# A change to a kernel

A Trainium2 kernel in raw Bass. Each change is traced through the code before it is run; then its result is given, and at the end why.

## The inputs

From the reference program:

~~~python
D_MODEL = 2048
BATCH = 1
SEQ = 256
DEPTH = 1
H_A = 8
DQK_A = 128
DV_A = 256
D_A = H_A * DV_A
QK_A = H_A * DQK_A
CHUNK = 64
CONV_K = 4
H_B = 16
D_NOPE = 128
D_ROPE = 64
D_HQK = D_NOPE + D_ROPE
D_VB = 128
D_B = H_B * D_VB
Q_LORA = 512
KV_LORA = 512
Q_BLOCK = 128
ROPE_THETA = 10000.0
EPS = 1e-6
NEG_INF = -1e30
SPLIT_SIZES = (QK_A, QK_A, D_A, D_A, H_A, H_A, D_A, Q_LORA, KV_LORA, D_ROPE, D_B, D_MODEL, D_MODEL)
N_IN = sum(SPLIT_SIZES)
MIX_WIDTH = D_MODEL
FOURIER_WIDTH = MIX_WIDTH // 2
N_FOURIER_GROUPS = 4
FOURIER_GROUP_DIM = FOURIER_WIDTH // N_FOURIER_GROUPS
ATTN_WIDTH = MIX_WIDTH - FOURIER_WIDTH
HEAD_DIM = 128
N_HEADS = ATTN_WIDTH // HEAD_DIM
WINDOW_DILATIONS = ((128, 1), (512, 4), (2048, 16))
D_FF = 4 * D_MODEL
IN_WIDTH = FOURIER_WIDTH + 3 * ATTN_WIDTH
RMS_EPS = 1e-6
_drawn_inputs = setup_inputs
def setup_inputs(seed=0):
    out = dict(first_inputs(seed))
    for name, value in second_inputs(seed + 1).items():
        if name != "x":
            out[name + "_2"] = value
    return out
def setup_inputs(seed=0):
    import zlib
    import numpy as np
    out = dict(_drawn_inputs(seed))
    spreads = {}
    factors = {'norm_g': 6.729,
     'mlstm_norm_g': 31.607,
     'q_lat_g': 8.0,
     'kv_lat_g': 8.0,
     'q_norm_g': 8.0,
     'k_norm_g': 8.0,
     'norm_mix_g_2': 19.491,
     'norm_mlp_g_2': 19.856,
     'norm_final_g_2': 7.493}
    for name, (base, spread) in spreads.items():
        noise = np.random.default_rng([zlib.crc32(name.encode()), seed]).standard_normal(out[name].shape)
        drawn = base * np.exp(spread * noise) if base else spread * noise
        out[name] = __import__('jax').numpy.asarray(drawn.astype(out[name].dtype))
    for name, factor in factors.items():
        out[name] = (out[name] * factor).astype(out[name].dtype)
    return out
~~~

## The kernel

This version passes the check below. Parts that the changes do not touch are left out, as marked.

~~~python
import concourse.bass as bass
from concourse import mybir
from contextlib import ExitStack, contextmanager
import numpy as np
P = 128
TOK, TT = 256, 2
D = 2048
KT = D // P
CW = 512
H_A, DK_A, DV_A = 8, 128, 256
H_B, D_NOPE, D_ROPE, D_HQK = 16, 128, 64, 192
H_2, HD_2 = 8, 128
# ... lines 13 to 62 left out
CONSTS = {}
PARAMS = {}
def _columns(table, names):
    at = 0
    for name, n in names:
        table[name] = slice(at, at + n)
        at += n
    return at
N_CONSTS = _columns(CONSTS, [("ident", 128), ("attn_mask", 384), ("ml_mask", 256)])
# ... lines 72 to 84 left out
    for g, at in enumerate(((8, 0), (9, 0), (13, 0), (13, 1), (14, 0), (14, 1), (14, 3), (14, 4))):
# ... lines 86 to 89 left out
class Tally:
    def __init__(self):
        self.n, self.reg, self.step = 0, None, 0
    def add(self, k=1):
        self.n += k
    def at(self, ahead=0):
        v = self.n + ahead
        return v if self.reg is None else self.reg * self.step + v
    def cycle(self, period):
        v = self.n // period + 1
        return v if self.reg is None else self.reg * (self.step // period) + v
# ... lines 101 to 110 left out
def build(nc, stream, x_in, consts_in, early_in, params_in, pos_in, dft_in, alibi_in, fg_in, wf_in, z_store, ga_store, gb_store,
# ... lines 112 to 116 left out
    with ctx:
# ... lines 118 to 127 left out
        qk_t = place("qk_t", [P, 2 * H_A, TOK], f32, 112)
        v_a = place("v_a", [P, TT, H_A, DV_A + 1], f32, 128)
# ... lines 130 to 134 left out
        qn_t = place("qn_t", [P, H_B, TOK], f32, 112)
        kn_t = place("kn_t", [P, H_B, TOK], f32, 128)
        yb = place("yb", [P, TT, D], f32, 144.25)
        qr_t = place("qr_t", [P, H_B // 2, TOK], f32, 160.25)
        kr_t = place("kr_t", [P, H_B // 2, TOK], f32, 168.25)
# ... lines 140 to 193 left out
        at = 192.25
        cst = place("cst", [P, N_CONSTS], f32, at)
        at += N_CONSTS * 4 / K
        par = place("par", [P, N_PARAMS], f32, at)
        at += N_PARAMS * 4 / K
        at = -(-at * K // 32) * 32 / K
        stg = place("stg", [P, TT, CW], f32, at)
        stg2 = place("stg2", [P, TT, CW], f32, at + 4)
        at += 8
        x_of["k1"] = x_of["k3"] = stg
        squares_of = {"r0": stg2, "r1": sq_odd, "k0": stg2, "k1": sq_odd, "k2": stg2, "q0": sq_odd, "k3": stg2,
                      "q1": sq_odd, "q2": stg2, "q3": sq_last}
        def little(name, shape, dt=f32):
            nonlocal at
            n = 1
            for s in shape[1:]:
                n *= s
            t = place(name, shape, dt, at)
            at += -(-n * 4 // 32) * 32 / K
            return t
        neg_half = little("neg_half", [P, 32])
        e_warm = little("e_warm", [P, 1])
        kr = little("kr", [P, TT, 64])
        cos = little("cos", [P, TT, 32])
        sin = little("sin", [P, TT, 32])
        m_fin = little("m_fin", [P, TOK])
        a_nat = little("a_nat", [P, TT, 8])
        expm = little("expm", [P, TT, 8])
        pos_i = little("pos_i", [P, TT], i32)
        pos_f = little("pos_f", [P, TT])
        ss1 = little("ss1", [P, TT])
        ms1 = little("ms1", [P, TT])
        inv1 = little("inv1", [P, TT])
        ss_l = little("ss_l", [P, 2, TT])
        ms_l = little("ms_l", [P, 2, TT])
        inv_l = little("inv_l", [P, 2, TT])
        ml_ss = little("ml_ss", [P, TT])
        ml_r = little("ml_r", [P, TT])
        ml_t = little("ml_t", [P, TT])
        ml_ms = little("ml_ms", [P, TT])
        ml_f = little("ml_f", [P, TT])
        ss_kr = little("ss_kr", [P, TT])
        ss_q = little("ss_q", [P, TT, H_B])
        ss_qr = little("ss_qr", [P, TT, H_B])
        inv_q = little("inv_q", [P, TT, H_B])
        ss_k = little("ss_k", [P, TT, 4])
        inv_k = little("inv_k", [P, TT, 4])
        nmax = little("nmax", [P, 2, TT])
        nb = little("nb", [P, 2, TT])
        den = little("den", [P, 2, TT])
        rden = little("rden", [P, TT])
        ss2 = little("ss2", [P, TT, 4])
        inv2 = little("inv2", [P, TT])
        inv3 = little("inv3", [P, TT])
# ... lines 248 to 253 stand in the diff
        proj_all = psum("proj", (P, 4, 512))
        proj = [proj_all[:, i, :] for i in range(4)]
        tbank = [psum(f"tbank{i}") for i in range(2)]
        bank_a = psum("bank_a")
        bank_b = psum("bank_b")
        parts = (tbank + [bank_a, bank_b], proj)
        parts_in = ([bank_a, bank_b] + tbank, proj)
        x_banks = tbank + [proj[2], proj[3], bank_a, bank_b] + tbank
        ident = cst[:, CONSTS["ident"]]
        def w_sums(i):
            if i < 2 * 5:
                return w_sum_vo[:, i % 2, :]
            return (w_sum_z if i < SUMS_IN else w_sum)[:, i % 2, :]
        def par_c(name, i=0):
            s = PARAMS[name]
            return par[:, s.start + i:s.start + i + 1]
        def sem(name):
            return ctx.enter_context(nc.semaphore(name))
        raw_landed = [sem(f"raw_landed{i}") for i in range(RING)]
        w_rounded = sem("w_rounded")
        w_rest = sem("w_rest")
        w_used = sem("w_used")
        proj_read = sem("proj_read")
        t_done = sem("t_done")
        t_hi = sem("t_hi")
        t_by_act = sem("t_by_act")
        t_by_dve = sem("t_by_dve")
        x_ready = [sem(f"x_ready{i}") for i in range(4)]
        ident_ready = sem("ident_ready")
        small_t = sem("small_t")
        cst_ready = sem("cst_ready")
        early_ready = sem("early_ready")
        par_ready = sem("par_ready")
        pos_ready = sem("pos_ready")
        dve_seq = sem("dve_seq")
        act_seq = sem("act_seq")
        pow_asked = sem("pow_asked")
        pow_done = sem("pow_done")
        pool_init = sem("pool_init")
        staged = sem("staged")
        sumsq = sem("sumsq")
        trig_arg = sem("trig_arg")
        trig = sem("trig")
        gate_in = sem("gate_in")
        gate_ln = sem("gate_ln")
        lf_ready = sem("lf_ready")
        f_sum = sem("f_sum")
        a_ready = sem("a_ready")
        a_row = sem("a_row")
        m_row = sem("m_row")
        m_col = sem("m_col")
        m_sum = sem("m_sum")
        m_exp = sem("m_exp")
        conv_done = sem("conv_done")
        conv_sig = sem("conv_sig")
        qk_ready = sem("qk_ready")
        sig = sem("sig")
        gated = sem("gated")
        z_out = sem("z_out")
        z_full = sem("z_full")
        v_ready = sem("v_ready")
        ml_s = sem("ml_s")
        ml_e = sem("ml_e")
        ml_w = sem("ml_w")
        ml_p = sem("ml_p")
        ml_o = sem("ml_o")
        ml_q = sem("ml_q")
        ml_done = sem("ml_done")
# ... lines 322 to 327 stand in the diff
        b_ready = sem("b_ready")
        p_ready = sem("p_ready")
        o_done = sem("o_done")
        o_read = sem("o_read")
        g_in = [sem("ga_in"), sem("gb_in")]
        x_again = sem("x_again")
        res_ready = sem("res_ready")
        alibi_in_s = sem("alibi_in_s")
        dft_in_s = sem("dft_in_s")
        uf_ready = sem("uf_ready")
        f_g = sem("f_g")
        f_ge = sem("f_ge")
        f_r = sem("f_r")
        f_re = sem("f_re")
        f_y = sem("f_y")
        f_hi = sem("f_hi")
        f_lo = sem("f_lo")
        crossed = sem("crossed")
        up_squared = sem("up_squared")
        m_rounded = sem("m_rounded")
        m_rest = sem("m_rest")
        fg_in_s = sem("fg_in_s")
        weighted = sem("weighted")
        tile_done = sem("tile_done")
        w_summed = sem("w_summed")
        ms_summed = sem("ms_summed")
        ms_rounded = sem("ms_rounded")
        ms_rest = sem("ms_rest")
        part_done = sem("part_done")
        part_read = sem("part_read")
        m_copied = sem("m_copied")
        whole_added = sem("whole_added")
        out_ready = sem("out_ready")
        out_ready_act = sem("out_ready_act")
        stored = sem("stored")
        GATED_IN = 2 + 8 + 8
        def wait(eng, s, value):
            if not isinstance(value, int) or value > 0:
                eng.wait_ge(s, value)
        x_v = x_in.rearrange("(t p) d -> p t d", p=P)
        out_v = out.rearrange("(t p) d -> p t d", p=P)
        block = ctx.enter_context(nc.Block())
        @block.sync
        def _(sp):
            ident_cols = CONSTS["ident"]
            sp.dma_start(cst[:, ident_cols], consts_in[:, ident_cols]).then_inc(ident_ready, 16)
            for c in range(4):
                if c == 2:
                    sp.dma_start(raw[:, 0, :], stream[0]).then_inc(raw_landed[0], 16)
                cols = slice(c * CW, (c + 1) * CW)
                sp.dma_start(nat[:, :, cols], x_v[:, :, cols]).then_inc(x_ready[c], 16)
            sp.dma_start(raw[:, 1, :], stream[1]).then_inc(raw_landed[1], 16)
            sp.dma_start(early[:, :], early_in).then_inc(early_ready, 16)
            for u in range(2, RING):
                sp.dma_start(raw[:, u, :], stream[u]).then_inc(raw_landed[u], 16)
            sp.dma_start(cst[:, ident_cols.stop:], consts_in[:, ident_cols.stop:]).then_inc(cst_ready, 16)
            for u in range(RING, UNITS):
                sp.wait_ge(w_rest, FIRST_PIECE[u - RING] + 2)
                sp.dma_start(raw[:, u % RING, :], stream[u]).then_inc(raw_landed[u % RING], 16)
            sp.wait_ge(out_ready, 2)
            sp.dma_start(out_v[:, 0, :], nat[:, 0, :]).then_inc(stored, 16)
            for n, c in ((3, 3), (4, 0)):
                cols = slice(c * CW, (c + 1) * CW)
                sp.wait_ge(out_ready, n)
                sp.dma_start(out_v[:, 1, cols], nat[:, 1, cols]).then_inc(stored, 16)
            sp.wait_ge(stored, 16 * 4)
        @block.gpsimd
        def _(pool):
            pool.dma_start(par[:, :], params_in).then_inc(par_ready, 16)
            pool.dma_start(pos_i[:, :], pos_in).then_inc(pos_ready, 16)
            nc.gpsimd.memset(neg_half[:, :], -0.5).then_inc(pool_init, 1)
            nc.gpsimd.memset(v_a[:, :, :, DV_A:DV_A + 1], 1.0).then_inc(pool_init, 1)
            nc.gpsimd.memset(mrow[:, :, 0:P], 0.0).then_inc(pool_init, 1)
            nc.gpsimd.memset(m_fin[:, :], 0.0).then_inc(pool_init, 1)
            pool.wait_ge(pool_init, 1)
            asked = Tally()
            def power(dst, src, width):
                asked.add()
                pool.wait_ge(pow_asked, asked.at())
                nc.gpsimd.tensor_tensor(dst, src, neg_half[:, 0:width], ALU.pow).then_inc(pow_done, 1)
            flat = lambda ap: ap.rearrange("p a b -> p (a b)")
            power(inv1[:, :], ms1[:, :], TT)
            pool.wait_ge(z_full, 1)
            pool.dma_start(z_store, z1[:, :, :]).then_inc(z_out, 16)
            power(flat(inv_l[:, :, :]), flat(ms_l[:, :, :]), 2 * TT)
            for h in range(4):
                power(ml_f[:, :], ml_ms[:, :], TT)
            pool.wait_ge(z_full, 2)
            pool.dma_start(ga_store, z2[:, :, :]).then_inc(z_out, 16)
            for h in range(4, H_A):
                power(ml_f[:, :], ml_ms[:, :], TT)
# ... lines 419 to 424 stand in the diff
                    power(flat(inv_k[:, :, :]), flat(ss_k[:, :, :]), TT * 4)
                if name[0] == "q":
                    asked.add()
                    pool.wait_ge(pow_asked, asked.at())
                    nc.gpsimd.tensor_tensor(inv_q[:, :, h], ss_q[:, :, h],
                                            neg_half[:, 0:TT * 4].rearrange("p (t h) -> p t h", t=TT),
                                            ALU.pow).then_inc(pow_done, 1)
            pool.wait_ge(w_used, RING + FIRST_PIECE[1 + 4 * 30 + 14])
            for c in range(4):
                cols = slice(c * CW, (c + 1) * CW)
                pool.dma_start(yb[:, :, cols], z_store[:, :, cols]).then_inc(yb_in[c], 16)
            pool.wait_ge(s_done, H_B)
            pool.dma_start(ga[:, :, :], ga_store).then_inc(g_in[0], 16)
            pool.dma_start(gb[:, :, :], gb_store).then_inc(g_in[1], 16)
            pool.wait_ge(w_used, RING + FIRST_PIECE[1 + 4 * 30 + 14 + 4 * 8] + 1)
            pool.dma_start(yb[:, :, :], x_v).then_inc(x_again, 16)
            pool.wait_ge(gated, GATED_IN + 8)
            pool.dma_start(alibi[:, :, :], alibi_in).then_inc(alibi_in_s, 16)
            pool.dma_start(dft[:, :, :], dft_in).then_inc(dft_in_s, 16)
            pool.dma_start(wf[:, :, :, :], wf_in).then_inc(dft_in_s, 16)
            power(inv2[:, :], ms1[:, :], TT)
            power(inv3[:, :], ms1[:, :], TT)
            pool.wait_ge(w_rest, FIRST_PIECE[SUM_UNITS[-1]] + 4)
            pool.dma_start(fg[:, :], fg_in).then_inc(fg_in_s, 16)
            for t in range(TT):
                power(inv4[:, t:t + 1], ms1[:, t:t + 1], 1)
        @block.tensor
        def _(pe):
            piece, chunk, tr = Tally(), Tally(), Tally()
            by_act, by_dve = Tally(), Tally()
            used = {by_act: t_by_act, by_dve: t_by_dve}
            readers = []
            aside = Tally()
            def group(src, by, n=4):
                if len(readers) > 1:
                    pe.wait_ge(used[readers[-2]], readers[-2].at(-1 if readers[-1] is readers[-2] else 0))
                readers.append(by)
                by.add()
                for b in range(n):
                    last = nc.tensor.transpose(tbank[(tr.n - aside.n) % 2][:, b * P:(b + 1) * P], src(b), ident)
                last.then_inc(t_done, 1)
                tr.add()
            asides = []
            def group_aside(src):
                if asides:
                    pe.wait_ge(t_by_dve, asides[-1])
                by_dve.add()
                asides.append(by_dve.n)
                for b in range(4):
                    last = nc.tensor.transpose(bank_b[:, b * P:(b + 1) * P], src(b), ident)
                last.then_inc(t_done, 1)
                tr.add()
                aside.add()
            def from_nat(buf, g):
# ... lines 479 to 547 left out
            def gates_slot(j):
# ... lines 549 to 554 left out
                if j == 2:
                    pe.wait_ge(lf_ready, 1)
                    pe.wait_ge(early_ready, 16)
                    nc.tensor.matmul(bank_a[:, 0:8], tri, lf[:, 0, :], start=True, stop=True)
                    nc.tensor.matmul(bank_a[:, 8:16], ones, lf[:, 0, :], start=True, stop=False)
                    nc.tensor.matmul(bank_a[:, 8:16], tri, lf[:, 1, :], start=False, stop=True).then_inc(f_sum, 1)
# ... lines 561 to 565 left out
                if j == 7:
                    pe.wait_ge(m_row, 1)
                    for t in range(TT):
                        last = nc.tensor.transpose(bank_a[:, 16 + 8 * t:24 + 8 * t], m_fin[0:8, t * P:(t + 1) * P],
                                                   cst[0:8, 0:8])
# ... lines 571 to 583 left out
            def weights(ahead, half):
                s = place_of(piece.n + ahead)
                cols = slice(half * CW, (half + 1) * CW)
                return hi_places[s][:, cols], lo_places[s][:, cols]
            def plain_step(kt, whole, hi, lo, first=False):
                for h in range(2):
                    pe.wait_ge(w_rest, piece.at(1))
                    for t in range(TT):
                        tok = slice(t * P, (t + 1) * P)
# ... lines 593 to 597 left out
            def sum_step(kt, whole, mixed, hi, lo, s_hi, s_lo, rest, first, end):
                t0, t1 = slice(0, P), slice(P, TOK)
# ... lines 600 to 616 left out
            def end_step(kt, whole, hi, lo):
                pe.wait_ge(w_rest, piece.at(2))
                for o in END_ORDER:
                    tok = slice(o // 2 * P, (o // 2 + 1) * P)
# ... lines 621 to 649 left out
            project(a_hi, a_lo, slot=lambda j: stg_slot(j, 4, at=(1, 3)))
            project(a_hi, a_lo)
            for p in range(PAIRS_IN):
                pair_in(p)
            project(a_hi, a_lo, free=(part_read, 5 * (PAIRS_IN - 1) + 1))
            pe.wait_ge(part_read, 5 * PAIRS_IN)
            project(a_hi, a_lo, slot=lambda j: stg_slot(j, 5))
            def mlstm_slot(h):
                def slot(j):
                    if h == 0:
                        stg_slot(j, 6)
                    if j == 1:
                        if h == 0:
                            pe.wait_ge(qk_ready, 8)
                            pe.wait_ge(m_row, 1)
                        wait(pe, ml_done, h)
                        q, k = qk_t[:, h, :], qk_t[:, H_A + h, :]
                        nc.tensor.matmul(bank_a[:, 0:TOK], k[:, 0:P], q, start=True, stop=True)
                        nc.tensor.matmul(bank_a[:, TOK:TOK + P], k[:, P:TOK], q[:, P:TOK], start=True, stop=True)
                        nc.tensor.matmul(bank_b[:, 0:TOK], cst[:, h:h + 1].to_broadcast([P, P]), m_fin[:, :],
                                         start=True, stop=True).then_inc(ml_s, 1)
                    if j == 4:
                        pe.wait_ge(ml_p, h + 1)
                        if h == 0:
                            pe.wait_ge(v_ready, 8)
                            pe.wait_ge(pool_init, 3)
                        pt = stg2[:, 1, 0:384]
                        nc.tensor.matmul(bank_b[:, 0:DV_A + 1], pt[:, 0:P], v_a[:, 0, h, :], start=True, stop=True)
                        nc.tensor.matmul(bank_a[:, 0:DV_A + 1], pt[:, P:2 * P], v_a[:, 0, h, :], start=True, stop=False)
                        nc.tensor.matmul(bank_a[:, 0:DV_A + 1], pt[:, 2 * P:3 * P], v_a[:, 1, h, :], start=False,
                                         stop=True).then_inc(ml_o, 1)
                return slot
            for h in range(H_A):
                project(a_hi, a_lo, slot=mlstm_slot(h))
            a_first = []
            def latent_slot(c, j):
                for kind, m, part in LATENT_GROUPS[c, j]:
                    if kind == "r":
                        if part == 0:
                            pe.wait_ge(roped, m + 1)
                        group(from_nat(roped_of[m], part), by_act)
                    elif kind == "q":
                        if part == 0:
                            pe.wait_ge(proj_read, 2 * chunk.n)
                        group(from_nat(x_of[f"q{m}"], part), by_act)
                    elif kind == "k":
                        if part == 0:
                            pe.wait_ge(k_scaled, m + 1)
                        group(from_nat(x_of[f"k{m}"], part) if part < 2 else from_nat(shared_of[m], 0), by_act)
                    else:
                        if part == 0:
                            a_first.append(by_dve.n)
                        (group_aside if part in ASIDE else lambda src: group(src, by_dve))(from_nat(nat, part))
# ... lines 703 to 716 stand in the diff
                group(lambda b: stg[:, h % 2, b * P:(b + 1) * P], by_act, n=3)
                return by_act.n
            def values_b(h, n):
                pe.wait_ge(t_by_act, n)
                if h == 0:
                    pe.wait_ge(t_by_dve, asides[-1])
                wait(pe, o_read, h)
                pt = stg2[:, h % 2, 0:384]
                v0, v1 = v_b[:, 0, h * P:(h + 1) * P], v_b[:, 1, h * P:(h + 1) * P]
                nc.tensor.matmul(bank_b[:, 0:P], pt[:, 0:P], v0, start=True, stop=True)
                nc.tensor.matmul(bank_b[:, P:2 * P], pt[:, P:2 * P], v0, start=True, stop=False)
                nc.tensor.matmul(bank_b[:, P:2 * P], pt[:, 2 * P:3 * P], v1, start=False, stop=True).then_inc(o_done, 1)
            t_of = {}
            def heads_b(n):
                h, odd = divmod(n, 2)
                if odd and h >= 0:
                    if h == 0:
                        pe.wait_ge(proj_read, 2 * 45)
                    values_b(h, t_of[h])
                if not odd:
                    if h >= 0:
                        t_of[h] = probs_b(h)
                    if h + 1 < H_B:
                        scores_b(h + 1)
            for c, name in enumerate(LATENT):
                def slot(j, c=c):
                    latent_slot(c, j)
                    if c == 13:
                        heads_b(j - 2)
                project(lat_hi, lat_lo, k0=0 if name[0] in "rq" else 4, pieces=NORM_LORA, slot=slot)
            def a_before(j):
                pe.wait_ge(t_by_dve, a_first[0] + j + 1)
            b_tail, b_head, b_before = turn(yb, lambda g: pe.wait_ge(o_read, 2 * g + 2))
            for c in range(4):
                def slot(j, c=c):
                    if c == 0:
                        latent_slot(14, j)
                    heads_b(8 * c + j)
                    if c == 3:
                        b_tail(j)
                project(a_hi, a_lo, slot=slot, before=a_before if c == 0 else None)
            def projection(head, before, tail):
                project(a_hi, a_lo, slot=head, before=before)
                project(a_hi, a_lo)
                project(a_hi, a_lo)
                project(a_hi, a_lo, slot=tail)
            y_tail, y_head, y_before = turn(nat, lambda g: pe.wait_ge(gated, GATED_IN + 2 * (g // 2 + 1)))
            projection(b_head, b_before, y_tail)
            r_tail, r_head, r_before = turn(nat, lambda g: pe.wait_ge(res_ready, 2 * (g // 2 + 1)))
            projection(y_head, y_before, r_tail)
            project(a_hi, a_lo, slot=r_head, before=r_before)
            for i in range(4):
                project(a_hi, a_lo, slot=lambda j: stg_slot(j, 7 + i, by_act))
            def scores_2(h):
                wait(pe, s_read, H_B + h)
                if h == 0:
                    pe.wait_ge(t_by_act, by_act.n)
                for t in range(TT):
                    last = nc.tensor.matmul(bank_a[:, t * TOK:(t + 1) * TOK], q2_t[:, h, t * P:(t + 1) * P], k2_t[:, h, :],
                                            start=True, stop=True)
                last.then_inc(s_done, 1)
            def probs_2(h):
                pe.wait_ge(p_ready, H_B + h + 1)
                group(lambda b: stg[:, h % 2, b * P:(b + 1) * P], by_act)
                return by_act.n
            def values_2(h, n):
                pe.wait_ge(t_by_act, n)
                wait(pe, o_read, H_B + h)
# ... lines 785 to 804 left out
            for c in range(2):
                def slot(j, c=c):
                    heads_2(8 * c + j)
                    if c and j >= 5:
                        pe.wait_ge(o_read, H_B + 2 * (j - 5) + 2)
# ... lines 810 to 818 left out
            def channels_dft(g):
                pe.wait_ge(f_ge, g + 1)
                wait(pe, f_re, g)
                if g == 0:
                    pe.wait_ge(s_read, H_B + H_2)
                for c2 in range(2):
                    for part, ks in enumerate((slice(0, N_COS), slice(N_COS, FD))):
                        for ct in range(2):
                            table = (1 + part) * FD + c2 * P
                            last = nc.tensor.matmul(bank_a[:, c2 * FD + ks.start:c2 * FD + ks.stop],
# ... lines 829 to 831 left out
            def fourier_map(g):
                pe.wait_ge(f_re, g + 1)
                wait(pe, f_lo, g)
                if g == 0:
                    pe.wait_ge(o_read, H_B + H_2)
# ... lines 837 to 867 left out
            up = Tally()
            def project_up(slot=None, before=None):
                banks = [proj[2 * (chunk.n % 2) + f] for f in range(2)]
                wait(pe, proj_read, chunk.at(-1) * 2)
                for j in range(NORM_UP):
# ... lines 873 to 876 left out
                    tiles = [(4 * j + k, f, slice(k * UP_W + f * P, k * UP_W + (f + 1) * P))
# ... lines 878 to 889 left out
            def project_last():
                wait(pe, proj_read, chunk.at(-1) * 2)
                begin = piece.n
                for t in range(TT):
                    for j in range(NORM_FULL):
# ... lines 895 to 898 left out
                        for k in range(2):
                            kt, cols = 2 * j + k, slice(k * CW, (k + 1) * CW)
# ... lines 901 to 930 left out
            sums = Tally()
# ... lines 932 to 951 left out
        def _(act):
            piece, done, chunk, tr, seq = Tally(), Tally(), Tally(), Tally(), Tally()
            sums = Tally()
# ... lines 955 to 959 left out
            def split(n=1):
                for _ in range(n):
# ... lines 962 to 975 left out
                    A(hi_places[s][:, 0:width], src, ACT.Copy).then_inc(w_rounded, 1)
# ... lines 977 to 989 left out
            aside = Tally()
# ... lines 991 to 995 left out
            def high(dst, kt, g=None, i=0, banks=tbank):
                b = transposed(banks)
                if g is None:
                    last = A(dst[:, kt:kt + 2, :], b[:, :].rearrange("p (a b) -> p a b", a=2), ACT.Copy)
                else:
                    for f in range(2):
                        last = A(dst[:, kt + f, :], b[:, f * TOK:(f + 1) * TOK], ACT.Copy, scale=par_c(g, i + f))
# ... lines 1003 to 1017 left out
            A(stg2[:, 0, 0:TOK], banks()[0][:, 0:TOK], ACT.Copy).then_inc(proj_read, 2)
# ... lines 1019 to 1033 left out
            def stage(inv, n):
                for t, b in enumerate(banks()):
                    last = A(stg[:, t, :], b[:, :], ACT.Copy, scale=inv[:, t:t + 1])
# ... lines 1037 to 1040 left out
            def round_x_sums(i):
                act.wait_ge(ms_summed, i + 1)
                A(xs_hi[:, i, :, :], xs[:, :, :], ACT.Copy).then_inc(ms_rounded, 1)
# ... lines 1044 to 1050 left out
            tiles = Tally()
            def v_columns(t, i):
                return v_a[:, t, 2 * i:2 * i + 2, 0:DV_A]
            def take_v(p, n):
                act.wait_ge(whole_added, 4 * (p + 1))
                for t in range(TT):
                    A(v_columns(t, 2 + n), joined[:, 2 * t + n, :].rearrange("p (h d) -> p h d", h=2), ACT.Copy,
# ... lines 1058 to 1080 left out
            def pair_in(p):
                for step in range(STEPS):
                    def slot(j):
                        if p == 0 and step == 0 and j == 1:
                            act.wait_ge(trig_arg, 2)
                            A(sin[:, :, :], sin[:, :, :], ACT.Sin).then_inc(trig, 1)
                            A(cos[:, :, :], cos[:, :, :], ACT.Sin).then_inc(trig, 1)
                        if step == 0:
                            take(p - 1, j)
                        if step == SUM_AT_IN[p][-1] + 1 and j == 0:
                            act.wait_ge(w_used, done.at(RING))
                            if p >= 5:
                                act.wait_ge(gated, tiles.at(2))
                            A(joined[:, 0, :], parts_in[1 - p % 2][0][:, :], ACT.Copy).then_inc(m_copied, 1)
                    pieces(4 if step in SUM_AT_IN[p] else 2, slot=slot)
                chunk.add(2)
            for i in range(2):
                pieces(slot=conv_slot if i == 0 else None)
                for t, b in enumerate(banks()):
                    A(v_columns(t, i), b[:, :].rearrange("p (h d) -> p h d", h=2), ACT.Copy,
                      scale=inv1[:, t:t + 1]).then_inc(proj_read, 1)
            for p in range(PAIRS_IN):
                pair_in(p)
            for i in range(2):
                def lat_slot(j, i=i):
                    if i == 0 and j < 2:
                        take(PAIRS_IN - 1, j)
                    if i == 0 and j == 4:
                        act.wait_ge(gated, tiles.at(2))
                    if i and 1 <= j <= 2:
                        high(lat_hi, 2 * (j - 1), "q_lat_g", 2 * (j - 1))
                pieces(slot=lat_slot)
                stage(inv1, 5 + i)
                for t in range(TT):
                    square_sum(stg2[:, t, :], stg[:, t, :], ss_l[:, i, t:t + 1])
            for h in range(H_A):
                def slot(j, h=h):
                    if h == 0 and 1 <= j <= 2:
                        high(lat_hi, 2 + 2 * j, "kv_lat_g", 2 * (j - 1))
                    if j == 1:
                        act.wait_ge(ml_e, 2 * h + 2)
                        A(stg2[:, 0, 0:384], stg2[:, 0, 0:384], ACT.Exp, scale=-1.0).then_inc(ml_w, 1)
                    if j == 4:
                        act.wait_ge(ml_o, h + 1)
                        for t, b in enumerate((bank_b, bank_a)):
                            A(stg[:, t, 0:DV_A], b[:, 0:DV_A], ACT.Square, accum_out=ml_ss[:, t:t + 1]).then_inc(ml_q, 1)
                pieces(slot=slot)
                dst = z2 if h < 4 else z1
                if h == 0:
                    act.wait_ge(z_out, 16)
                for t, b in enumerate(banks()):
                    last = A(dst[:, t, (h % 4) * CW:(h % 4 + 1) * CW], b[:, :], ACT.Copy, scale=inv1[:, t:t + 1])
                    last.then_inc(proj_read, 1)
                if h >= 3:
# ... lines 1135 to 1142 stand in the diff
                else:
                    A(dst.rearrange("p a b -> p (a b)"), src, ACT.Copy, scale=scale).then_inc(t_by_act, 1)
            act.wait_ge(pow_done, 2)
            act.wait_ge(ml_done, H_A)
            def latent_slot(c, j):
                for kind, m, part in LATENT_GROUPS[c, j]:
                    f = 4 * m + 2 * part
                    if kind == "r":
                        out_group(qr_t[:, f:f + 2, :])
                    elif kind == "q":
                        out_group(qn_t[:, f:f + 2, :], par_c("q_nope_g"))
                    elif kind == "k" and part < 2:
                        out_group(kn_t[:, f:f + 2, :], par_c("k_nope_g"))
                    elif kind == "k":
                        out_group(kr_t[:, 2 * m:2 * m + 2, :])
                    else:
                        if part in (4, 6):
                            act.wait_ge(squared, 6 if part == 4 else 10)
                        high(a_hi, 2 * part, "ml_g", 2 * part, [bank_b] if part in ASIDE else tbank)
                        aside.add(part in ASIDE)
            def turn_tail(j, g=None):
                if 1 <= j <= 6:
                    high(a_hi, 2 * (j - 1), g, 2 * (j - 1))
# ... lines 1166 to 1176 stand in the diff
                    act.wait_ge(b_ready, h + 1)
                    s = stg[:, h % 2, :]
                    A(s[:, 0:P], s[:, 0:P], ACT.Exp, bias=nb[:, h % 2, 0:1], scale=inv_q[:, 0, h:h + 1],
# ... lines 1180 to 1185 stand in the diff
                name, t0 = LATENT[c], 2 * ((chunk.n - 1) % 2)
                before = sum(other[0] != "v" for other in LATENT[:c])
                wait(act, squared, before - 1)
                for t in range(TT):
                    A(squares_of[name][:, t, :], proj[t0 + t][:, :], ACT.Square,
                      scale=(inv_cq if name[0] in "rq" else inv_ckv)[:, t:t + 1]).then_inc(proj_read, 1)
            for c, name in enumerate(LATENT):
                def slot(j, c=c):
# ... lines 1194 to 1199 stand in the diff
                act.wait_ge(proj_read, chunk.n * 2)
                if name[0] == "v":
                    m = int(name[1])
                    if m == 0:
                        act.wait_ge(z_out, 16 * 6)
                    A(v_b[:, 1, m * CW:(m + 1) * CW], banks()[1][:, :], ACT.Copy, scale=inv_ckv[:, 1:2]).then_inc(proj_read, 1)
                    continue
                if name == "q3":
                    act.wait_ge(squared, 8)
                for t, b in enumerate(banks()):
                    last = A(x_of[name][:, t, :], b[:, :], ACT.Copy, scale=(inv_cq if name[0] in "rq" else inv_ckv)[:, t:t + 1])
                    if name[0] == "q":
                        last.then_inc(proj_read, 1)
            assert chunk.n == 45, chunk.n
            for c in range(4):
                def slot(j, c=c):
                    if c == 0:
                        latent_slot(14, j)
                    heads_b(8 * c + j)
                    if c == 3:
                        turn_tail(j)
                pieces(slot=slot)
                for t, b in enumerate(banks()):
                    A(nat[:, t, c * CW:(c + 1) * CW], b[:, :], ACT.Copy).then_inc(proj_read, 1)
            act.wait_ge(g_in[0], 16)
            act.wait_ge(g_in[1], 16)
            for c in range(4):
                def slot(j, c=c):
                    if c == 0:
                        turn_head(j)
                    if c == 3:
                        turn_tail(j)
                    if j == 6:
                        act.wait_ge(gated, GATED_IN + 2 * c)
                        for t in range(TT):
                            A(stg[:, t, :], ga[:, t, c * CW:(c + 1) * CW], ACT.Sigmoid).then_inc(sig, 1)
                            A(stg2[:, t, :], gb[:, t, c * CW:(c + 1) * CW], ACT.Sigmoid).then_inc(sig, 1)
                pieces(slot=slot)
                chunk.add()
            def res_squares(c, n):
                act.wait_ge(res_ready, n)
                for t in range(TT):
                    square_sum(stg2[:, t, :], nat[:, t, c * CW:(c + 1) * CW], ss2[:, t, c:c + 1])
            for c in range(4):
                def slot(j, c=c):
                    if c == 0:
                        turn_head(j)
                    if c == 3:
                        turn_tail(j, "mix_g")
                    if c and j == 3:
                        res_squares(c - 1, 2 * c)
                pieces(slot=slot)
                chunk.add()
# ... lines 1253 to 1266 left out
            def heads_2(n):
                h, odd = divmod(n, 2)
                if not odd and h >= 0:
                    b = transposed()
                    wait(act, o_done, H_B + h - 1)
                    A(stg2[:, h % 2, :], b[:, :], ACT.Copy).then_inc(t_by_act, 1)
                if odd and h + 1 < H_2:
                    h += 1
                    act.wait_ge(b_ready, H_B + h + 1)
# ... lines 1276 to 1280 left out
            for i in range(2):
# ... lines 1282 to 1289 left out
                for t, b in enumerate(banks()):
                    A(v2[:, t, i * CW:(i + 1) * CW], b[:, :], ACT.Copy, scale=inv2[:, t:t + 1]).then_inc(proj_read, 1)
            for c in range(2):
# ... lines 1293 to 1300 left out
                for t, b in enumerate(banks()):
                    A(uf[:, t, c * CW:(c + 1) * CW], b[:, :], ACT.Copy, scale=inv2[:, t:t + 1]).then_inc(proj_read, 1)
            split()
            high(a_hi, 4)
            def dft_out(g):
                wait(act, f_r, g - 1)
                act.wait_ge(f_g, g + 1)
                A(g_sb[:, g % 2, :, :].rearrange("p a b -> p (a b)"), proj[g][:, :], ACT.Copy, scale=1.0 / FD).then_inc(f_ge, 1)
            def mapped(g):
                act.wait_ge(f_y, g + 1)
                A(a_hi[:, 8 + 2 * g:10 + 2 * g, :], bank_b[:, :].rearrange("p (a b) -> p a b", a=2),
                  ACT.Copy).then_inc(f_hi, 1)
# ... lines 1313 to 1334 left out
            def round_hidden(c):
                act.wait_ge(up_squared, up.at(c + 1))
                A(m_hi[:, 2 * c:2 * c + 2, :].rearrange("p a b -> p (a b)"), stg2[:, c % 2, :],
                  ACT.Copy).then_inc(m_rounded, 1)
            def round_sums(i):
                act.wait_ge(ms_summed, ms_sums.at(i + 1))
                A(ms_hi[:, i, :, :], ms[:, :, :], ACT.Copy).then_inc(ms_rounded, 1)
# ... lines 1342 to 1344 left out
            def pair(q):
                for step in range(STEPS):
                    def slot(j):
                        if q % 2 == 0 and step == 0 and j == 0:
                            round_hidden(UP_CHUNKS - 1)
                        if step == SUM_AT[-1] + 1 and j == 0:
# ... lines 1351 to 1355 left out
                            A(stg[:, 0, :], parts[1 - q % 2][0][:, :], ACT.Copy).then_inc(m_copied, 1)
                    pieces(4 if step in SUM_AT else 2, slot=slot)
            up, ms_sums = Tally(), Tally()
            ms_sums.add(len(GROUPS_IN))
            split(RING_DEEP - RING)
            for n in range(N_SLABS):
                for c in range(UP_CHUNKS):
# ... lines 1363 to 1378 left out
                    A(stg[:, c % 2, :].rearrange("p (f t) -> p f t", f=2), b, ACT.Copy).then_inc(crossed, 1)
# ... lines 1380 to 1398 left out
            cols = slice(CW, 3 * CW)
            A(nat[:, 1, cols], nat[:, 1, cols], ACT.Copy, scale=inv4[:, 1:2]).then_inc(out_ready_act, 1)
# ... lines 1401 to 1403 left out
        def _(dve):
            piece, done, chunk, tr, seq, his = (Tally() for _ in range(6))
# ... lines 1406 to 1448 left out
            aside = Tally()
# ... lines 1450 to 1512 left out
            def gates_slot(j):
# ... lines 1514 to 1525 left out
                if j == 2:
                    dve.wait_ge(f_sum, 1)
                    chain(V.tensor_copy(f_nat[:, :, :], bank_a[:, 0:16].rearrange("p (t h) -> p t h", t=2)))
# ... lines 1529 to 1537 left out
                if j == 5:
                    dve.wait_ge(pool_init, 4)
                    V.tensor_scalar(m_fin[0:8, :], mrow[:, 0, P:P + TOK], 0.0, None, MAX).then_inc(m_row, 1)
                if j == 7:
                    dve.wait_ge(m_col, 1)
                    V.tensor_tensor(expm[:, :, :], f_nat[:, :, :], bank_a[:, 16:32].rearrange("p (t h) -> p t h", t=2),
# ... lines 1544 to 1601 left out
            tiles = Tally()
# ... lines 1603 to 1689 left out
            mask = cst[:, CONSTS["ml_mask"]]
            dve.wait_ge(cst_ready, 16)
            for h in range(H_A):
                def slot(j, h=h):
# ... lines 1694 to 1705 left out
                    if j == 2:
                        dve.wait_ge(ml_w, h + 1)
                        V.scalar_tensor_tensor(pt, bank_a[:, 0:384], DK_A ** -0.5, e, MUL, MUL).then_inc(ml_p, 1)
                    if j == 4:
# ... lines 1710 to 1712 left out
                        for t, b in enumerate((bank_b, bank_a)):
# ... lines 1714 to 1716 left out
                        for t, b in enumerate((bank_b, bank_a)):
# ... lines 1718 to 1723 left out
                    if j == 5:
                        dve.wait_ge(pow_done, 3 + h)
                        chain(V.tensor_tensor(ml_r[:, :], ml_f[:, :], ml_r[:, :], MUL))
                        for t, b in enumerate((bank_b, bank_a)):
                            o = nat[:, t, h * DV_A:(h + 1) * DV_A]
                            last = V.scalar_tensor_tensor(o, b[:, 0:DV_A], ml_r[:, t:t + 1], o, MUL, MUL)
                        last.then_inc(ml_done, 1)
# ... lines 1731 to 1738 left out
            n_squares = Tally()
# ... lines 1740 to 1815 left out
            def heads_b(n):
                h, odd = divmod(n, 2)
                if not odd:
# ... lines 1819 to 1821 left out
                    if h == H_B:
# ... lines 1823 to 1827 left out
                    V.tensor_tensor(s, bank_a[:, 0:384], cst[:, CONSTS["attn_mask"]], ADD).then_inc(s_read, 1)
# ... lines 1829 to 1889 left out
            res = Tally()
# ... lines 1891 to 1905 left out
            def heads_2(n):
                h, odd = divmod(n, 2)
                if not odd:
# ... lines 1909 to 1913 left out
                    n = H_B + h
# ... lines 1915 to 1920 left out
                    V.scalar_tensor_tensor(s, bank_a[:, :], HD_2 ** -0.5, alibi[:, h, :], MUL, ADD).then_inc(s_read, 1)
# ... lines 1922 to 1924 left out
                elif h >= 0:
                    finish_head(h, H_B + h, y2, False)
# ... lines 1927 to 1938 left out
            def mapped(g):
                dve.wait_ge(f_hi, g + 1)
                k = slice(8 + 2 * g, 10 + 2 * g)
                V.tensor_tensor(a_lo[:, k, :], bank_b[:, :].rearrange("p (a b) -> p a b", a=2),
                                a_hi[:, k, :].bitcast(f32), SUB).then_inc(f_lo, 1)
            def real_part(g):
                dve.wait_ge(f_r, g + 1)
                wait(dve, f_y, g)
                both = bank_a[:, :].rearrange("p (c k) -> p c k", c=2)
# ... lines 1948 to 2043 left out
            up, ms_sums = Tally(), Tally()
# ... lines 2045 to 2113 left out
def _stream(i):
# ... lines 2115 to 2126 left out
    uq = i["w_uq"][0].reshape(LORA, H_B, D_HQK)
    ukv = i["w_ukv"][0].reshape(LORA, H_B, D_NOPE + 128)
# ... lines 2129 to 2156 left out
def _consts():
# ... lines 2158 to 2160 left out
    r[:, CONSTS["ident"]] = np.eye(P)
    ahead = np.where(n[None, :] > n[:, None], -BIG, 0.0)
    r[:, CONSTS["attn_mask"]] = np.concatenate([ahead, np.zeros((P, P)), ahead], axis=1)
    r[:, CONSTS["ml_mask"]] = np.concatenate([np.where(n[:, None] > n[None, :], BIG, 0.0), np.zeros((P, P))], axis=1)
# ... lines 2165 to 2175 left out
    seen = np.zeros((TOK, TOK))
# ... lines 2177 to 2208 left out
~~~

## The check

Each version is built for the chip and then run in the instruction-level simulator with its race detector on. The run must end, and the outputs must be finite and agree with the reference within bounds. A version can fail by a data race, a semaphore race, a deadlock, NaN or inf, wrong values, a read of memory that it has not written, or a refusal by the build. The simulator fills memory that was never written with NaN and refuses most reads of bytes that still belong to an earlier tile. The race detector takes semaphore waits and drains, with what follows from them, as order. Queue order serves between TensorE's matmuls and transposes, except in the row-tile case below; on another engine it does not order a compute instruction's write after an earlier compute instruction's read, whatever the distance. It also counts as data races, when nothing orders them, two engines on one PSUM bank and 32-partition quadrant, reads included; two matmuls from different row tiles of one tiling mode into one bank and quadrant; and two Pool instructions in which different Q7 cores both read or both write the same 16 partitions, the cores being counted from each operand's start partition. A wait on an engine's compute instruction covers its earlier compute instructions. Most reads of SBUF or PSUM bytes last written under another tensor's name are refused, padding included.

## Change 1, to the kernel above

~~~diff
--- before.py
+++ after.py
@@ -248,6 +248,7 @@
         inv3_sq = little("inv3_sq", [P, TT])
         inv3_neg = little("inv3_neg", [P, TT])
         inv4 = little("inv4", [P, TT])
+        k_rot = (m_fin[:, :], cst[:, CONSTS["ml_mask"]])
         assert base + at * K <= nc.sbuf_usable_end, (at, nc.sbuf_usable_end)
         def psum(name, shape=(P, 512)):
             return ctx.enter_context(nc.psum_tensor(name, list(shape), f32))
@@ -322,6 +323,8 @@
         squared = sem("squared")
         roped = sem("roped")
         k_scaled = sem("k_scaled")
+        k_rot_clear = sem("k_rot_clear")
+        k_rot_ready = sem("k_rot_ready")
         yb_in = [sem(f"yb_in{i}") for i in range(4)]
         s_done = sem("s_done")
         s_read = sem("s_read")
@@ -419,6 +422,9 @@
                 pool.wait_ge(z_full, 3 + h - 4)
                 c = slice((h - 4) * CW, (h - 3) * CW)
                 pool.dma_start(gb_store[:, :, c], z1[:, :, c]).then_inc(z_out, 16)
+            pool.wait_ge(ml_done, H_A)
+            nc.gpsimd.memset(k_rot[0][64:P, :], 0.0)
+            nc.gpsimd.memset(k_rot[1][0:64, :], 0.0).then_inc(k_rot_clear, 1)
             for name in LATENT:
                 h = slice(4 * int(name[1]), 4 * int(name[1]) + 4)
                 if name[0] == "k":
@@ -703,14 +709,16 @@
             pe.wait_ge(ml_done, H_A)
             def scores_b(h):
                 wait(pe, s_read, h)
-                r = slice(64 * (h % 2), 64 * (h % 2) + 64)
+                if h == 0:
+                    pe.wait_ge(k_rot_clear, 1)
+                pe.wait_ge(k_rot_ready, h + 1)
                 tiles = ((0, P, 0), (1, TOK, P))
                 for t, keys, to in tiles:
                     nc.tensor.matmul(bank_a[:, to:to + keys], qn_t[:, h, t * P:(t + 1) * P], kn_t[:, h, 0:keys],
                                      start=(t == 0), stop=False)
                 for t, keys, to in tiles:
-                    last = nc.tensor.matmul(bank_a[:, to:to + keys], qr_t[r, h // 2, t * P:(t + 1) * P],
-                                            kr_t[r, h // 2, 0:keys], start=False, stop=(t == TT - 1))
+                    last = nc.tensor.matmul(bank_a[:, to:to + keys], qr_t[:, h // 2, t * P:(t + 1) * P],
+                                            k_rot[h % 2][:, 0:keys], start=False, stop=(t == TT - 1))
                 last.then_inc(s_done, 1)
             def probs_b(h):
                 pe.wait_ge(p_ready, h + 1)
@@ -1135,8 +1143,10 @@
                     act.wait_ge(proj_read, chunk.at() * 2)
                     act.sem_inc(z_full, 1)
             inv_cq, inv_ckv = inv_l[:, 0, :], inv_l[:, 1, :]
+            copied = Tally()
             def out_group(dst, scale=None):
                 b = transposed()
+                copied.add()
                 src = b[:, :]
                 if scale is None:
                     A(dst.rearrange("p a b -> p (a b)"), src, ACT.Copy).then_inc(t_by_act, 1)
@@ -1166,11 +1176,17 @@
             def turn_head(j, g=None):
                 if 2 <= j <= 3:
                     high(a_hi, 2 * (j + 4), g, 2 * (j + 4))
+            def place_key(h):
+                if h < H_B:
+                    act.wait_ge(t_by_act, copied.at())
+                    r = slice(64 * (h % 2), 64 * (h % 2) + 64)
+                    A(k_rot[h % 2][r, :], kr_t[r, h // 2, :], ACT.Copy).then_inc(k_rot_ready, 1)
             def heads_b(n):
                 h, odd = divmod(n, 2)
                 if not odd and h >= 0:
                     b = transposed()
                     wait(act, o_done, h - 1)
+                    copied.add()
                     A(stg2[:, h % 2, 0:384], b[:, 0:384], ACT.Copy).then_inc(t_by_act, 1)
                 if odd and h + 1 < H_B:
                     h += 1
@@ -1180,6 +1196,7 @@
                       accum_out=den[:, h % 2, 0:1])
                     A(s[:, P:384], s[:, P:384], ACT.Exp, bias=nb[:, h % 2, 1:2], scale=inv_q[:, 1, h:h + 1],
                       accum_out=den[:, h % 2, 1:2]).then_inc(p_ready, 1)
+                    place_key(h + 2)
             def squares(c):
                 if c < 0 or LATENT[c][0] in "vq":
                     return
@@ -1194,6 +1211,9 @@
                     if j == 0:
                         squares(c - 1)
                     latent_slot(c, j)
+                    if c == 11 and j == 0:
+                        place_key(0)
+                        place_key(1)
                     if c == 13:
                         heads_b(j - 2)
                 pieces(NORM_LORA, slot=slot)
~~~

### Trace

1. The hunks, in order.
- Allocation: `k_rot = (m_fin[:, :], cst[:, CONSTS["ml_mask"]])`, two aliases of existing SBUF tensors, each [128, 256] f32. No new space.
- Semaphores: `k_rot_clear`, `k_rot_ready`.
- Pool: a wait on `ml_done` ≥ 8, a memset of `m_fin[64:128, :]`, a memset of `cst[0:64, 512:768]`; only the second carries `k_rot_clear`.
- TensorE `scores_b`: waits on `k_rot_clear` (h = 0) and `k_rot_ready` ≥ h+1; the rope matmuls into `bank_a` now take all 128 partitions of `qr_t[:, h // 2]` and `k_rot[h % 2]`.
- ScalarE `out_group`: new tally `copied`.
- ScalarE `place_key(h)`: waits on `t_by_act`, copies 64 partitions of `kr_t` into `k_rot[h % 2]`, increments `k_rot_ready`; `heads_b` adds to `copied`.
- ScalarE `heads_b`: `place_key(h + 2)` after the second Exp.
- ScalarE latent loop: `place_key(0)` and `place_key(1)` at c = 11, j = 0.

2. Shapes and names. `_columns` gives ident 0:128, attn_mask 128:512, ml_mask 512:768, so `k_rot[1]` is 256 columns wide, as is `m_fin` ([P, TOK]). `keys` is 128 or 256 and fits both. All new accesses of `k_rot` go through the names `m_fin` and `cst`, so no byte of it is read under a foreign name. `m_fin` is fully written by its early memset, `cst[:, 128:]` by the DMA behind `cst_ready`. The copies run partition 0–63 to 0–63 or 64–127 to 64–127, SBUF to SBUF, which ScalarE can do. The Pool memsets target SBUF only.

3. Values. For even h, r = 0:64: `k_rot[0][0:64]` holds the key and `k_rot[0][64:128]` is zero. The 128-row contraction of `qr_t[:, h // 2]` then equals the old 64-row one, with the odd head's query multiplied by zero. For odd h the halves are mirrored in `k_rot[1]`. `place_key(0)` overwrites `m_fin[0:8]`, which held the mLSTM row, and `place_key(1)` overwrites the lower mask half, so nothing stale remains. `qr_t` is written over all partitions by `out_group(qr_t[:, f:f + 2, :])`. The `start` and `stop` flags are unchanged. The arithmetic agrees.

4. Do the new writes come after the old readers? TensorE reads `m_fin[:, :]` in the matmul that increments `ml_s`; the last is head 7. ScalarE waits `ml_e` ≥ 16 and raises `ml_w`, VectorE waits `ml_w` and later raises `ml_done` to 8. The VectorE lines that raise `ml_e` and read `mask` (1694 to 1705) are left out, so the link from `ml_s` is not printed. A printed route exists as well: the `ml_o` matmul of head 7 follows the `m_fin` read on TensorE, and ScalarE waits `act.wait_ge(ml_o, h + 1)`. VectorE's last `ml_done` instruction covers its earlier reads of the mask. Pool has `pool.wait_ge(ml_done, H_A)` before the memsets, and ScalarE has `act.wait_ge(ml_done, H_A)` before the latent loop. The early `memset(m_fin[:, :], 0.0)` reaches that chain through `dve.wait_ge(pool_init, 4)`. These orders hold.

5. The `k_rot_ready` count. Increments: heads 0 and 1 at c = 11 give 1 and 2. In `heads_b`, an odd n sets h to n // 2 + 1. With c = 13, j = 1: n = −1, `divmod` gives (−1, 1), h becomes 0, the Exps of head 0 run, then `place_key(2)` gives 3. n = 1 gives head 1 and `place_key(3)`, value 4. Middle: head 7 places key 9, value 10. Head 13 places key 15, value 16; heads 14 and 15 call `place_key(16)` and `place_key(17)`, which `if h < H_B` skips. Key h is increment h+1 of one engine in order, matching `pe.wait_ge(k_rot_ready, h + 1)`.

6. Can TensorE and ScalarE wait on each other? `scores_b(h + 1)` needs key h+1, placed after the Exps of head h−1, which need `scores_b(h − 1)` through `b_ready`. `scores_b(0)` at c = 13, j = 0 needs key 0 from c = 11. `k_rot_clear` needs `ml_done` and Pool's earlier waits, which are met before the latent phase. No cycle appears on these lines.

7. Does `place_key(h + 2)` overwrite a buffer that `scores_b(h)` still reads? Both use `k_rot[h % 2]`. ScalarE has waited `b_ready` ≥ h+1, raised by VectorE after the op on `bank_a` that raises `s_read`. The wait on `s_done` before that op lies in lines 1823 to 1827, which are left out. `scores_b(h + 1)` reads the other buffer. The previous ScalarE write, key h, is ordered through `k_rot_ready` and that same chain. Nothing printed opens this.

8. `act.wait_ge(t_by_act, copied.at())`. `t_by_act` is raised by `out_group` and by the copy in `heads_b`, both counted in `copied`; earlier printed groups in the mLSTM phase use `high`, which is separate. If the count is exact, the wait covers every earlier ScalarE write of `kr_t`. Whether `kr_t[:, h // 2]` is written by c = 11, j = 0 for heads 0 and 1, and in time for later heads, depends on `LATENT_GROUPS`, which is left out.

9. The two memsets as neighbours. The first writes partitions 64–127 of `m_fin` with no increment. The check states that a wait on an engine's compute instruction covers its earlier compute instructions, so `pe.wait_ge(k_rot_clear, 1)` orders both before the matmul reads. That closes the TensorE side.

10. Do different Q7 cores write the same 16 partitions in unordered Pool instructions? The check counts cores from each operand's start partition. The first memset starts at partition 64: core 0 takes 64–79, core 1 80–95, core 2 96–111, core 3 112–127. The second starts at 0: cores 0–3 take 0–63. These two share no partition. The next Pool instruction comes from the `LATENT` loop: `power(flat(inv_k[:, :, :]), ...)` or the `inv_q` op, each writing all 128 partitions from 0. There cores 4–7 write partitions 64–127, the same 16-partition groups that cores 0–3 write in the first memset. The rule as the check words it names partitions, not bytes.

11. Is that pair ordered? Between the memsets and the next power Pool executes only `pool.wait_ge(pow_asked, asked.at())`. The Trainium skill, GPSIMD Engine Reference, says consecutive Pool instructions are no barrier between the cores, and it asks for a wait on the producer's completion semaphore where a Pool instruction reads partitions that a different core wrote in the preceding one. Pool never waits on `k_rot_clear`. The only waiter is TensorE in `scores_b(0)` at c = 13. The first power for `inv_k` must finish before its `k_scaled`, its k groups and key 0 at c = 11, so it precedes that wait, and its `pow_asked` cannot follow from `k_rot_clear`. The backward side closes: the last `ml_f` power is ordered by `dve.wait_ge(pow_done, 3 + h)` and `ml_done`. The forward side stays open on every schedule.

12. Weighing. Values, counts and the TensorE waits close on printed lines; steps 7 and 8 rest partly on lines left out. The one open fault is the memset at start partition 64 against the first latent `power`: different cores, the same partitions 64–127, no ordering wait. It is met in the latent phase, before any `place_key`. The doubt is whether the detector also requires the same bytes, in which case the version would pass. The forecast is a data race between Pool instructions.

Verdict before the run: it fails with a data race (chance of passing: 42 in 100).

### Result

The version failed with a data race.

~~~text
RaceCondition: Serialization hazard (Pool instruction with Q7 core 0 writing SBUF partitions 64-79 then Pool instruction with Q7 core 4 writing SBUF partitions 64-79): the earlier instruction is Pool instruction #28 and engine Pool is only synchronized with Pool instructions through #26 when the current instruction issues; two Q7 cores both reading, or both writing, the same 16 SBUF partitions at the same time can corrupt data and hang the Pool engine (seen on trn2 hardware). Make the Pool engine wait for the earlier instruction's completion before it issues the current one.
Earlier instruction:
I-937 :  PL Memset wait:S[ml_done]>=8 out=[dt.float32@m_fin_132_set+16384:[[256, 64], [1, 256]]] mode=Const constant=0 
Current instruction:
I-940 :  PL TensorTensor wait:S[pow_asked]>=11 out=[dt.float32@inv_k_153_set:[[8, 128], [1, 8]]] in=[dt.float32@ss_k_152_set:[[8, 128], [1, 8]], dt.float32@neg_half_127_set:[[32, 128], [1, 8]]] op=AluOpType.pow  update:S[pow_done]++1
~~~

## Trying a fix

Steps 10 and 11 found this fault. Pool instruction #28 is the memset of `m_fin[64:128]`, whose core 0 writes 64-79; the current `inv_k` power writes 64-79 with core 4. Pool is synchronized only through #26. A Pool wait on `k_rot_clear` covers both memsets.

~~~diff
--- before.py
+++ after.py
@@ -426,4 +426,5 @@
             nc.gpsimd.memset(k_rot[0][64:P, :], 0.0)
             nc.gpsimd.memset(k_rot[1][0:64, :], 0.0).then_inc(k_rot_clear, 1)
+            pool.wait_ge(k_rot_clear, 1)
             for name in LATENT:
                 h = slice(4 * int(name[1]), 4 * int(name[1]) + 4)
~~~

The wait stands between the memsets and every later `power`. The second memset raises `k_rot_clear` to 1 and a wait on it covers the first, so the core clash closes. The count stays 1, so TensorE is unaffected and no cycle arises. The risk left is a second fault in the unprinted `LATENT_GROUPS` or in the `copied` count of step 8; both look sound, so a pass is likely. Chance of passing: 86 in 100.

The patched version passed the check.

The pass confirms that `pool.wait_ge(k_rot_clear, 1)` orders both memsets before the latent powers; the patched version was not run on a chip. It cures the fault and keeps the whole change, giving up only the overlap of the memsets with Pool's later work. The forecast judged `LATENT_GROUPS` and `copied` sound partly on left-out lines; the run found no fault there. Deleting the first memset is another place to mend, not tested here.

## Why change 1 failed

The deciding rule is the check's: different Q7 cores, counted from each operand's start partition, that write the same 16 partitions in unordered Pool instructions race, whatever the tensors. Before the change, the printed Pool compute operands all started at partition 0, so each core kept to its own partitions and the powers needed no wait between cores.

The message reports corruption and hangs on trn2. The Trainium skill, GPSIMD Engine Reference, agrees that consecutive Pool instructions are no barrier.

The trace in hindsight. Steps 10 and 11 decided it, and they hold. The doubt of step 12 is settled: `m_fin` and `inv_k` share no bytes, and the detector still objects. Steps 4, 7 and 8 rested on left-out lines; step 11 assumed that the first power precedes `scores_b(0)` without the printed `LATENT` order, while the message shows only that nothing ordered that power after the memset. The patched version keeps the lines behind steps 7 and 8, so those doubts close in the simulator. The trace missed that, on the printed lines, the first memset is redundant: `nc.gpsimd.memset(m_fin[:, :], 0.0)` zeroes partitions 64-127, and the other printed writes touch only 0:8 and 0:64.

To carry over. When a change adds a Pool compute instruction whose operand starts at another partition than those of its Pool neighbours, map cores to partitions for both, even on other tensors. Where different cores both read or both write the same 16 partitions, look for an order that makes Pool issue the later instruction only after the earlier one has completed, such as a Pool wait on the earlier one's completion semaphore.
